# Starting credit for the act_T_filled, y_ready and combined semaphores of the expert loop, with its waits renumbered

A Trainium2 kernel in raw Bass, reviewed for correctness before it was run.

## The reference

~~~python
import jax, jax.numpy as jnp
from jax import lax
import numpy as np
D_MODEL = 1024
BATCH = 1
SEQ = 256
DEPTH = 1
MEM_LEN = 256
MOBA_HEAD_DIM = 64
MOBA_HEADS = (D_MODEL // 2) // MOBA_HEAD_DIM
MOBA_WIDTH = MOBA_HEADS * MOBA_HEAD_DIM
MOBA_BLOCK = 256
MOBA_TOPK = 3
MOBA_Q_CHUNK = 16
GDN_HEAD_DIM = 128
GDN_HEADS = (D_MODEL // 2) // GDN_HEAD_DIM
GDN_WIDTH = GDN_HEADS * GDN_HEAD_DIM
GDN_CONV = 4
GDN_CHUNK = 64
MIX_WIDTH = MOBA_WIDTH + GDN_WIDTH
IN_SPLITS = [MOBA_WIDTH, MOBA_WIDTH, MOBA_WIDTH, 3 * GDN_WIDTH, GDN_WIDTH, GDN_HEADS, GDN_HEADS]
IN_PROJ_WIDTH = sum(IN_SPLITS)
XATTN_HEADS = 4
XATTN_HEAD_DIM = 128
XATTN_WIDTH = XATTN_HEADS * XATTN_HEAD_DIM
N_EXPERTS = 32
TOP_K = 4
D_FF_EXPERT = D_MODEL
SWIGLU_LIMIT = 7.0
SWIGLU_ALPHA = 1.702
MOE_BLOCK = 128
RMS_EPS = 1e-6
kernel_name = 'hybrid_moba_gdn_moe_block'
def rms_norm(x, g):
    xf = x.astype(jnp.float32)
    y = xf * lax.rsqrt(jnp.mean(xf * xf, axis=-1, keepdims=True) + RMS_EPS)
    return (y * g.astype(jnp.float32)).astype(x.dtype)
def l2norm(x):
    xf = x.astype(jnp.float32)
    return (xf * lax.rsqrt(jnp.sum(xf * xf, axis=-1, keepdims=True) + RMS_EPS)).astype(x.dtype)
def split_last(t, sizes):
    return jnp.split(t, np.cumsum(sizes)[:-1].tolist(), axis=-1)
def moba_attention(q, k, v):
    B, S, H, d = q.shape
    s_pad = -(-S // MOBA_BLOCK) * MOBA_BLOCK
    pad = ((0, 0), (0, s_pad - S), (0, 0), (0, 0))
    q, k, v = (jnp.pad(t, pad).transpose(0, 2, 1, 3) for t in (q, k, v))
    nb = s_pad // MOBA_BLOCK
    k_sel_n = min(MOBA_TOPK, nb)
    k_blk = k.reshape(B, H, nb, MOBA_BLOCK, d)
    v_blk = v.reshape(B, H, nb, MOBA_BLOCK, d)
    k_mean = jnp.mean(k_blk.astype(jnp.float32), axis=3)
    gate = jnp.einsum('bhsd,bhnd->bhsn', q.astype(jnp.float32), k_mean)
    q_blk = jnp.arange(s_pad) // MOBA_BLOCK
    past = jnp.arange(nb)[None, :] < q_blk[:, None]
    gate = jnp.where(past[None, None], gate, -jnp.inf)
    _, sel_idx = lax.top_k(gate, k_sel_n)
    sel_valid = jnp.arange(k_sel_n)[None, :] < q_blk[:, None]
    scale = d ** -0.5
    b_ix = jnp.arange(B)[:, None, None, None]
    h_ix = jnp.arange(H)[None, :, None, None]
    def chunk_attend(c):
        start = c * MOBA_Q_CHUNK
        q_c = lax.dynamic_slice_in_dim(q, start, MOBA_Q_CHUNK, axis=2)
        sel_c = lax.dynamic_slice_in_dim(sel_idx, start, MOBA_Q_CHUNK, axis=2)
        valid_c = lax.dynamic_slice_in_dim(sel_valid, start, MOBA_Q_CHUNK, axis=0)
        blk = start // MOBA_BLOCK
        k_own = lax.dynamic_index_in_dim(k_blk, blk, axis=2, keepdims=False)
        v_own = lax.dynamic_index_in_dim(v_blk, blk, axis=2, keepdims=False)
        k_g = k_blk[b_ix, h_ix, sel_c]
        v_g = v_blk[b_ix, h_ix, sel_c]
        s_sel = jnp.einsum('bhqd,bhqkjd->bhqkj', q_c, k_g).astype(jnp.float32) * scale
        s_sel = jnp.where(valid_c[None, None, :, :, None], s_sel, -jnp.inf)
        s_sel = s_sel.reshape(B, H, MOBA_Q_CHUNK, k_sel_n * MOBA_BLOCK)
        q_pos = start + jnp.arange(MOBA_Q_CHUNK)
        k_pos = blk * MOBA_BLOCK + jnp.arange(MOBA_BLOCK)
        s_own = jnp.einsum('bhqd,bhjd->bhqj', q_c, k_own).astype(jnp.float32) * scale
        s_own = jnp.where((k_pos[None, :] <= q_pos[:, None])[None, None], s_own, -jnp.inf)
        p = jax.nn.softmax(jnp.concatenate([s_sel, s_own], axis=-1), axis=-1).astype(v.dtype)
        p_sel = p[..., :k_sel_n * MOBA_BLOCK].reshape(B, H, MOBA_Q_CHUNK, k_sel_n, MOBA_BLOCK)
        p_own = p[..., k_sel_n * MOBA_BLOCK:]
        return (jnp.einsum('bhqkj,bhqkjd->bhqd', p_sel, v_g)
                + jnp.einsum('bhqj,bhjd->bhqd', p_own, v_own))
    out = lax.map(chunk_attend, jnp.arange(s_pad // MOBA_Q_CHUNK))
    out = out.transpose(1, 0, 3, 2, 4).reshape(B, s_pad, H, d)
    return out[:, :S]
def causal_short_conv(x, w):
    S = x.shape[1]
    xp = jnp.pad(x, ((0, 0), (GDN_CONV - 1, 0), (0, 0)))
    return sum(w[j] * xp[:, j:j + S] for j in range(GDN_CONV))
def gated_delta_rule(q, k, v, g, beta):
    B, S, H, dk = q.shape
    dv = v.shape[-1]
    out_dtype = v.dtype
    C = GDN_CHUNK
    N = S // C
    f32 = jnp.float32
    def to_chunks(t):
        t = jnp.moveaxis(t.astype(f32), 2, 1)
        return t.reshape(B, H, N, C, *t.shape[3:])
    q, k, v, g, beta = (to_chunks(t) for t in (q, k, v, g, beta))
    q = q * dk ** -0.5
    g = jnp.cumsum(g, axis=-1)
    idx = jnp.arange(C)
    causal = idx[:, None] >= idx[None, :]
    strict = idx[:, None] > idx[None, :]
    decay = jnp.exp(jnp.where(causal, g[..., :, None] - g[..., None, :], -jnp.inf))
    k_beta = k * beta[..., None]
    a_strict = jnp.where(strict, jnp.einsum('bhnid,bhnjd->bhnij', k_beta, k) * decay, 0.0)
    rhs = jnp.concatenate([v * beta[..., None], k_beta * jnp.exp(g)[..., None]], axis=-1)
    uw = lax.linalg.triangular_solve(a_strict + jnp.eye(C, dtype=f32), rhs,
                                     left_side=True, lower=True, unit_diagonal=True)
    u, w = uw[..., :dv], uw[..., dv:]
    qk = jnp.einsum('bhnid,bhnjd->bhnij', q, k) * decay
    g_last = g[..., -1]
    q_dec = q * jnp.exp(g)[..., None]
    k_dec = k * jnp.exp(g_last[..., None] - g)[..., None]
    xs = tuple(jnp.moveaxis(t, 2, 0) for t in (u, w, qk, q_dec, k_dec, g_last))
    def step(state, inp):
        u_n, w_n, qk_n, qd_n, kd_n, gl_n = inp
        v_new = u_n - jnp.einsum('bhck,bhkv->bhcv', w_n, state)
        o_n = (jnp.einsum('bhck,bhkv->bhcv', qd_n, state)
               + jnp.einsum('bhij,bhjv->bhiv', qk_n, v_new))
        state = state * jnp.exp(gl_n)[..., None, None] + jnp.einsum('bhck,bhcv->bhkv', kd_n, v_new)
        return state, o_n
    _, o = lax.scan(step, jnp.zeros((B, H, dk, dv), f32), xs)
    o = o.transpose(1, 0, 3, 2, 4).reshape(B, S, H, dv)
    return o.astype(out_dtype)
def gated_deltanet(qkv, z, b, a, conv_w, A_log, dt_bias, norm_g):
    B, S, _ = qkv.shape
    qkv = jax.nn.silu(causal_short_conv(qkv, conv_w))
    q, k, v = (t.reshape(B, S, GDN_HEADS, GDN_HEAD_DIM) for t in jnp.split(qkv, 3, axis=-1))
    q, k = l2norm(q), l2norm(k)
    beta = jax.nn.sigmoid(b.astype(jnp.float32))
    g = -jnp.exp(A_log.astype(jnp.float32)) * jax.nn.softplus(a.astype(jnp.float32) + dt_bias.astype(jnp.float32))
    o = gated_delta_rule(q, k, v, g, beta)
    o = rms_norm(o, norm_g) * jax.nn.silu(z).reshape(B, S, GDN_HEADS, GDN_HEAD_DIM)
    return o.reshape(B, S, GDN_WIDTH)
def parallel_mixer(h, w_in, conv_w, A_log, dt_bias, gdn_norm_g, moba_norm_g, w_out):
    B, S, _ = h.shape
    proj = h @ w_in
    mq, mk, mv, gqkv, gz, gb, ga = split_last(proj, IN_SPLITS)
    heads = lambda t: t.reshape(B, S, MOBA_HEADS, MOBA_HEAD_DIM)
    o_moba = moba_attention(heads(mq), heads(mk), heads(mv)).reshape(B, S, MOBA_WIDTH)
    o_moba = rms_norm(o_moba, moba_norm_g)
    o_gdn = gated_deltanet(gqkv, gz, gb, ga, conv_w, A_log, dt_bias, gdn_norm_g)
    return jnp.concatenate([o_moba, o_gdn], axis=-1) @ w_out
def memory_cross_attention(h, m, w_q, w_kv, w_o):
    B, S, _ = h.shape
    M = m.shape[1]
    q = (h @ w_q).reshape(B, S, XATTN_HEADS, XATTN_HEAD_DIM)
    k, v = (t.reshape(B, M, XATTN_HEADS, XATTN_HEAD_DIM) for t in jnp.split(m @ w_kv, 2, axis=-1))
    s = jnp.einsum('bshd,bmhd->bhsm', q, k).astype(jnp.float32) * XATTN_HEAD_DIM ** -0.5
    p = jax.nn.softmax(s, axis=-1).astype(v.dtype)
    o = jnp.einsum('bhsm,bmhd->bshd', p, v).reshape(B, S, XATTN_WIDTH)
    return o @ w_o
def moe_ffn(h, router_w, router_b, w_gate_up, b_gate_up, w_down, b_down):
    B, S, D = h.shape
    T = B * S
    hf = h.reshape(T, D)
    logits = (hf @ router_w + router_b).astype(jnp.float32)
    top_logits, top_idx = lax.top_k(logits, TOP_K)
    gates = jax.nn.softmax(top_logits, axis=-1).astype(h.dtype)
    n_rows = T * TOP_K
    flat_e = top_idx.reshape(-1)
    flat_tok = jnp.arange(n_rows, dtype=jnp.int32) // TOP_K
    flat_gate = gates.reshape(-1)
    order = jnp.argsort(flat_e)
    e_sorted = flat_e[order]
    counts = jnp.bincount(flat_e, length=N_EXPERTS)
    padded = (counts + MOE_BLOCK - 1) // MOE_BLOCK * MOE_BLOCK
    group_start = jnp.cumsum(counts) - counts
    padded_end = jnp.cumsum(padded)
    padded_start = padded_end - padded
    dest = padded_start[e_sorted] + (jnp.arange(n_rows) - group_start[e_sorted])
    n_blocks = -(-n_rows // MOE_BLOCK) + N_EXPERTS
    R = n_blocks * MOE_BLOCK
    row_tok = jnp.zeros((R,), jnp.int32).at[dest].set(flat_tok[order])
    row_gate = jnp.zeros((R,), h.dtype).at[dest].set(flat_gate[order])
    block_expert = jnp.minimum(
        jnp.searchsorted(padded_end, jnp.arange(n_blocks) * MOE_BLOCK, side='right'), N_EXPERTS - 1)
    x_rows = hf[row_tok].reshape(n_blocks, MOE_BLOCK, D)
    def expert_block(args):
        xb, e = args
        gu = xb @ w_gate_up[e] + b_gate_up[e]
        gate, up = gu[..., :D_FF_EXPERT], gu[..., D_FF_EXPERT:]
        gate = jnp.minimum(gate, SWIGLU_LIMIT)
        up = jnp.clip(up, -SWIGLU_LIMIT, SWIGLU_LIMIT)
        act = (up + 1.0) * gate * jax.nn.sigmoid(SWIGLU_ALPHA * gate)
        return act @ w_down[e] + b_down[e]
    y_rows = lax.map(expert_block, (x_rows, block_expert))
    y = jnp.zeros_like(hf).at[row_tok].add(y_rows.reshape(R, D) * row_gate[:, None])
    return y.reshape(B, S, D)
def setup_inputs(seed: int = 0) -> dict:
    key = jax.random.key(seed)
    ks = jax.random.split(key, 32)
    f32 = jnp.float32
    nrm = lambda k, shape, s: jax.random.normal(k, shape, f32) * s
    gain = lambda k, n: 1.0 + 0.01 * jax.random.normal(k, (DEPTH, n), f32)
    L = DEPTH
    dt = jnp.exp(jax.random.uniform(ks[6], (L, GDN_HEADS), f32, np.log(1e-3), np.log(1e-1)))
    return {
        'x': nrm(ks[0], (BATCH, SEQ, D_MODEL), 1.0),
        'mem': nrm(ks[1], (BATCH, MEM_LEN, D_MODEL), 1.0),
        'norm_mix_g': gain(ks[2], D_MODEL),
        'w_in': nrm(ks[3], (L, D_MODEL, IN_PROJ_WIDTH), D_MODEL ** -0.5),
        'gdn_conv_w': nrm(ks[4], (L, GDN_CONV, 3 * GDN_WIDTH), GDN_CONV ** -0.5),
        'gdn_A_log': jnp.log(jax.random.uniform(ks[5], (L, GDN_HEADS), f32, 1.0, 16.0)),
        'gdn_dt_bias': dt + jnp.log(-jnp.expm1(-dt)),
        'gdn_norm_g': gain(ks[7], GDN_HEAD_DIM),
        'moba_norm_g': gain(ks[8], MOBA_WIDTH),
        'w_out': nrm(ks[9], (L, MIX_WIDTH, D_MODEL), MIX_WIDTH ** -0.5),
        'norm_xattn_g': gain(ks[10], D_MODEL),
        'norm_mem_g': gain(ks[11], D_MODEL),
        'xattn_w_q': nrm(ks[12], (L, D_MODEL, XATTN_WIDTH), D_MODEL ** -0.5),
        'xattn_w_kv': nrm(ks[13], (L, D_MODEL, 2 * XATTN_WIDTH), D_MODEL ** -0.5),
        'xattn_w_o': nrm(ks[14], (L, XATTN_WIDTH, D_MODEL), XATTN_WIDTH ** -0.5),
        'norm_ffn_g': gain(ks[15], D_MODEL),
        'router_w': nrm(ks[16], (L, D_MODEL, N_EXPERTS), D_MODEL ** -0.5),
        'router_b': nrm(ks[17], (L, N_EXPERTS), 0.01),
        'w_gate_up': nrm(ks[18], (L, N_EXPERTS, D_MODEL, 2 * D_FF_EXPERT), D_MODEL ** -0.5),
        'b_gate_up': nrm(ks[19], (L, N_EXPERTS, 2 * D_FF_EXPERT), 0.01),
        'w_down': nrm(ks[20], (L, N_EXPERTS, D_FF_EXPERT, D_MODEL), D_FF_EXPERT ** -0.5),
        'b_down': nrm(ks[21], (L, N_EXPERTS, D_MODEL), 0.01),
        'final_norm_g': 1.0 + 0.01 * jax.random.normal(ks[22], (D_MODEL,), f32),
    }
def reference(x, mem, norm_mix_g, w_in, gdn_conv_w, gdn_A_log, gdn_dt_bias, gdn_norm_g,
              moba_norm_g, w_out, norm_xattn_g, norm_mem_g, xattn_w_q, xattn_w_kv, xattn_w_o,
              norm_ffn_g, router_w, router_b, w_gate_up, b_gate_up, w_down, b_down, final_norm_g):
    for l in range(DEPTH):
        x = x + parallel_mixer(rms_norm(x, norm_mix_g[l]), w_in[l], gdn_conv_w[l], gdn_A_log[l],
                               gdn_dt_bias[l], gdn_norm_g[l], moba_norm_g[l], w_out[l])
        x = x + memory_cross_attention(rms_norm(x, norm_xattn_g[l]), rms_norm(mem, norm_mem_g[l]),
                                       xattn_w_q[l], xattn_w_kv[l], xattn_w_o[l])
        x = x + moe_ffn(rms_norm(x, norm_ffn_g[l]), router_w[l], router_b[l], w_gate_up[l],
                        b_gate_up[l], w_down[l], b_down[l])
    return rms_norm(x, final_norm_g)
_drawn_inputs = setup_inputs
def setup_inputs(seed=0):
    import zlib
    import numpy as np
    out = dict(_drawn_inputs(seed))
    spreads = {}
    factors = {'gdn_norm_g': 5.091,
     'moba_norm_g': 2.737,
     'norm_xattn_g': 8.0,
     'norm_mem_g': 8.0,
     'b_gate_up': 64.0,
     'b_down': 64.0,
     'final_norm_g': 180.434,
     'norm_ffn_g': 8.0,
     'router_b': 27.005}
    for name, (base, spread) in spreads.items():
        noise = np.random.default_rng([zlib.crc32(name.encode()), seed]).standard_normal(out[name].shape)
        drawn = base * np.exp(spread * noise) if base else spread * noise
        out[name] = __import__('jax').numpy.asarray(drawn.astype(out[name].dtype))
    for name, factor in factors.items():
        out[name] = (out[name] * factor).astype(out[name].dtype)
    return out
~~~

## The kernel before

This version passed the check below.

Parts that the change does not touch are left out, as marked.

~~~python
from contextlib import ExitStack
import numpy as np
import concourse.bass as bass
from concourse import mybir
F32 = mybir.dt.float32
BF16 = mybir.dt.bfloat16
I32 = mybir.dt.int32
U32 = mybir.dt.uint32
ALU = mybir.AluOpType
ACT = mybir.ActivationFunctionType
AX = mybir.AxisListType
P = 128
HALF = 64
D_MODEL = 1024
SEQ = 256
TILES = SEQ // P
KB = D_MODEL // P
GH = 4
MH = 8
MHD = 64
CHUNK = 64
LEVELS = 6
E = 32
TOPK = 4
SLOTS = 64
PASSES = SEQ // SLOTS
PAIRS = E // 2
RING = 6
SLOT = 4096
PAIR_CHUNKS = 12
PICKS = PAIRS + 1
EPS = 1e-6
NEG = -1.0e30
LIMIT = 7.0
GATHER_BANK, GATED_BANK, GATE_BANK, UP_BANK, ACT_T_BANK, Y_BANK = (0, 5), 6, (1, 3), (2, 4), (0, 5), 6
COMBINE_BANK = {1: 1, 0: 3}
ALPHA = 1.702
W_ORDER = ["gdn_k", "gdn_q", "gdn_v", "moba_q", "moba_k", "moba_v", "gdn_z", "mem_k", "mem_v",
           "out_a", "out_b", "x_q", "x_o"]
PRE = len(W_ORDER)
ROWS = {"mix": 0, "mem": 8, "xattn": 16, "ffn": 24, "moba": 32, "gdn": 36, "conv": 37}
N_ROWS = 37 + 4 * 12
JOBS = ["const_cols", "x_T0", "x_T1", "mem_T0", "mem_T1", "gdn_k", "gdn_q", "gdn_v", "gdn_ba",
        "moba_q", "moba_k", "moba_v", "tok_k", "tok_q", "tok_v", "gdn_z", "mem_k", "mem_v",
        "cum_g", "row_g", "k_T", "q_T", "kk", "qk", "swap0"]
_MOBA = [f"{s}{h}" for h in range(4) for s in ("score", "probs_T", "pv")]
# ... lines 47 to 58 left out
JOB = {name: n for n, name in enumerate(JOBS)}
def bass_hybrid_block(nc, x, mem, norm_mix_g, w_in, gdn_conv_w, gdn_A_log, gdn_dt_bias, gdn_norm_g,
                      moba_norm_g, w_out, norm_xattn_g, norm_mem_g, xattn_w_q, xattn_w_kv, xattn_w_o,
                      norm_ffn_g, router_w, router_b, w_gate_up, b_gate_up, w_down, b_down, final_norm_g, out):
    with ExitStack() as ctx:
        sems = {}
        def S(name):
            if name not in sems:
                sems[name] = ctx.enter_context(nc.semaphore(name))
            return sems[name]
        ring = ctx.enter_context(nc.sbuf_tensor("ring", [P, RING * SLOT], F32))
        work = ctx.enter_context(nc.sbuf_tensor("work", [P, 27136], F32))
        small = ctx.enter_context(nc.sbuf_tensor("small", [P, 1440], F32))
# ... lines 72 to 80 left out
        QKT, MQ, MK, MV, OM, KM, VM, PP, PT = 17408, 18432, 20480, 21504, 22528, 23552, 24576, 25600, 26368
# ... lines 82 to 157 left out
        iota_s = tiny(SLOTS)
        before = tiny(P, BF16)
        ones = tiny(P, BF16)
        ss, rstd = tiny(TILES), tiny(TILES)
# ... lines 162 to 197 left out
        ps = ctx.enter_context(nc.psum_tensor("ps", [P, 4096], F32))
# ... lines 199 to 243 left out
        def _(sp):
# ... lines 245 to 253 left out
            for n, name in enumerate(W_ORDER):
# ... lines 255 to 258 left out
                sp.dma_start(slot(s).rearrange("p (k n) -> p k n", n=src.shape[2]), src) \
                    .then_inc(S(f"slot_loaded{s}"), 16)
            def load_pair(i, before):
                gu = [w_gate_up[0, bass.ds(2 * i + k, 1)].rearrange("e (k p) n -> p (e k) n", p=P) for k in range(2)]
                dn = [w_down[0, bass.ds(2 * i + k, 1)].rearrange("e (k p) n -> p (e k) n", p=P) for k in range(2)]
                for c in range(PAIR_CHUNKS):
# ... lines 265 to 267 left out
                    else:
                        src = dn[(c - 8) // 2][:, 4 * (c % 2):4 * (c % 2) + 4, :]
                    sp.wait_ge(S(f"slot_free{s}"), 2 * before + use)
                    sp.dma_start(slot(s).rearrange("p (k n) -> p k n", n=src.shape[2]), src) \
                        .then_inc(S(f"slot_loaded{s}"), 16)
# ... lines 273 to 285 left out
        def _(pool):
# ... lines 287 to 302 left out
            nc.gpsimd.iota(iota_s, pattern=[[1, SLOTS]], base=0, channel_multiplier=0,
                           allow_small_or_imprecise_dtypes=True).then_inc(S("iota_ready"), 1)
            own(pool, nc.gpsimd.memset(before, 1.0), "pool_step")
            nc.gpsimd.affine_select(out=before, in_=before, compare_op=ALU.is_gt, fill=0.0, base=0,
                                    pattern=[[1, P]], channel_multiplier=-1).then_inc(S("before_ready"), 1)
            nc.gpsimd.memset(ones, 1.0).then_inc(S("before_ready"), 1)
# ... lines 309 to 330 left out
        def _(act):
# ... lines 332 to 392 left out
            evacuate("mem_k", km_T, pair("mem_k").rearrange("p (b n) -> p b n", n=SEQ))
            evacuate("mem_v", vm_sb, halves("mem_v"))
            root(r16, "l2_sums", 1, "l2_root")
            drained(act, "cum_g")
            nc.scalar.activation(e_g, g_cum, ACT.Exp).then_inc(S("e_g_ready"), 1)
            act.wait_ge(S("decay_args"), 1)
            nc.scalar.activation(decay, decay, ACT.Exp, scale=-1.0).then_inc(S("decay_ready"), 1)
            nc.scalar.activation(decay_T, decay_T, ACT.Exp).then_inc(S("decay_ready"), 1)
            nc.scalar.activation(k_decay, k_decay, ACT.Exp).then_inc(S("decay_ready"), 1)
            nc.scalar.activation(e_last, e_last, ACT.Exp).then_inc(S("decay_ready"), 1)
            evacuate("k_T", k_T, blocks("k_T"))
            evacuate("q_T", q_T, blocks("q_T"))
            def moba_probs(hp):
                act.wait_ge(S("moba_bias"), hp + 1)
                for h in range(2):
                    n = 2 * (2 * hp + h)
                    nc.scalar.activation(m_p[:, h, 0:P], m_p[:, h, 0:P], ACT.Exp, bias=m_bias[:, 2 * h:2 * h + 1],
                                         scale=MHD ** -0.5, accum_out=m_sum[:, n:n + 1])
                    last = nc.scalar.activation(m_p[:, h, P:384], m_p[:, h, P:384], ACT.Exp,
                                                bias=m_bias[:, 2 * h + 1:2 * h + 2], scale=MHD ** -0.5,
                                                accum_out=m_sum[:, n + 1:n + 2])
                last.then_inc(S("moba_exp"), 1)
            for name in JOBS[JOB["swap0"] + 1:JOB["u"]]:
                if name.startswith("score"):
                    moba_probs(int(name[-1]))
                elif name.startswith("probs_T"):
                    filled(act, name)
                    drain_done(nc.scalar.copy(m_pT, halves(name)[:, :, 0:384]), name)
                elif name.startswith("swap"):
                    evacuate(name, swap, blocks(name))
            evacuate("u", u_sb, blocks("u"))
            evacuate("w_T", w_T, blocks("w_T"))
            root(ss, "moba_mean", 1, "moba_root")
            evacuate("intra0", o_gdn[:, 0:4, :], blocks("intra0")[:, 0:4, :])
            evacuate("intra1", o_gdn[:, 4:8, :], blocks("intra1")[:, 0:4, :])
            root(r16[:, 0:8], "gdn_mean", 1, "gdn_root")
            act.wait_ge(S("gdn_gated"), 1)
            act.dma_start(router_sb, router_w[0].rearrange("(k p) n -> p k n", p=P)).then_inc(S("router_loaded"), 16)
            act.dma_start(router_bias, router_b[0].partition_broadcast(P)).then_inc(S("router_loaded"), 16)
            for t in range(TILES):
                drained(act, f"mix_out{t}")
            squares(x_sb, xn, ss, "x1_squared")
            root(rstd, "x1_mean", 1, "x1_root")
            evacuate("x_q", xq_T, pair("x_q").rearrange("p (b n) -> p b n", n=SEQ))
            for t in range(TILES):
                act.wait_ge(S("x_bias_ready"), t + 1)
                filled(act, f"x_score{t}")
                sc = pair(f"x_score{t}").rearrange("p (b n) -> p b n", n=SEQ)
                for h in range(GH):
                    last = nc.scalar.activation(x_p[t][:, h, :], sc[:, h, :], ACT.Exp,
                                                bias=x_bias[:, 4 * t + h:4 * t + h + 1], scale=P ** -0.5,
                                                accum_out=x_sum[:, 4 * t + h:4 * t + h + 1])
                drain_done(last, f"x_score{t}")
            evacuate("x_pv", oT[:, 0:4, :], pair("x_pv").rearrange("p (b n) -> p b n", n=SEQ))
            for t in range(TILES):
                drained(act, f"x_out{t}")
            squares(x_sb, xn, ss, "x2_squared")
            root(rstd, "x2_mean", 1, "x2_root")
            act.wait_ge(S("top_bias_ready"), 1)
            for t in range(TILES):
                nc.scalar.activation(top_e[:, t, 0:TOPK], top8[:, t, 0:TOPK], ACT.Exp, bias=top_bias[:, t:t + 1],
                                     accum_out=top_s[:, t:t + 1]).then_inc(S("top_exp"), 1)
            def expert(n, b):
                act.wait_ge(S("gate_clipped"), n)
                nc.scalar.activation(sig_sb, gate_sb, ACT.Sigmoid, scale=ALPHA).then_inc(S("gate_sigmoid"), 1)
                act.wait_ge(S("act_T_filled"), n)
                nc.scalar.copy(act_T, bank(b).rearrange("p (b n) -> p b n", n=P)).then_inc(S("act_T_ready"), 1)
            def expert_pairs(base):
                with act.Fori(0, PAIRS) as i:
                    expert(act.snap(base + 2 * i + 1), ACT_T_BANK[0])
                    expert(act.snap(base + 2 * i + 2), ACT_T_BANK[1])
            expert_pairs(0)
            act.wait_ge(S("count_ready"), 1)
            most = act.value_load(count_i[0:1, 0:1], min_val=0, max_val=SEQ)
            with act.Fori(1, PASSES) as r:
                with act.If(most > r * SLOTS):
                    expert_pairs(r * E)
            act.dma_start(final_gain, final_norm_g.partition_broadcast(P)).then_inc(S("final_gain_loaded"), 16)
            act.wait_ge(S("x_final"), 1)
            squares(x_sb, out_sb, ss, "x3_squared")
            root(rstd, "x3_mean", 1, "x3_root")
        @block.vector
        def _(v):
            def step(ins):
                own(v, ins, "dve_step")
            v.wait_ge(S("indices_ready"), 1)
            p_row, p_col, j_sh, i_sh, i_bit, j_f, i_f, b_f = idx_tiles()
            for l in range(LEVELS):
                nc.vector.tensor_single_scalar(i_sh[:, l:l + 1], p_col, l, ALU.logical_shift_right) \
                    .then_inc(S("dve_step"), 1)
            steps["dve_step"] = LEVELS
            v.wait_ge(S("dve_step"), LEVELS)
            step(nc.vector.tensor_single_scalar(i_bit, i_sh, 1, ALU.bitwise_and))
            nc.vector.tensor_copy(i_f, i_sh)
            step(nc.vector.tensor_copy(b_f, i_bit))
            for l in range(LEVELS):
                step(nc.vector.tensor_single_scalar(j_sh, p_row, l, ALU.logical_shift_right))
                step(nc.vector.tensor_copy(j_f, j_sh))
                step(nc.vector.tensor_scalar(j_f, j_f, i_f[:, l:l + 1], -1.0, ALU.subtract, ALU.is_equal))
                step(nc.vector.tensor_scalar(level_mask[:, l, :], j_f, b_f[:, l:l + 1], None, ALU.mult))
            def mean(acc, dst, n, after, count, name):
                v.wait_ge(S(after), count)
                nc.vector.tensor_scalar(dst, acc, 1.0 / n, EPS, ALU.mult, ALU.add).then_inc(S(name), 1)
            def invert(dst, after, count=1):
                v.wait_ge(S(after), count)
                step(nc.vector.reciprocal(dst, dst))
            def normalise(dst, src, r, name):
                for t in range(TILES):
                    nc.vector.tensor_scalar(dst[:, t, :], src[:, t, :], r[:, t:t + 1], None, ALU.mult) \
                        .then_inc(S(name), 1)
            def gained_T(name, dst, t, gain):
                filled(v, name)
                drain_done(nc.vector.tensor_tensor(
                    dst[:, :, t * P:(t + 1) * P], blocks(name),
                    spread(cols[:, ROWS[gain]:ROWS[gain] + KB], P), ALU.mult), name)
            mean(ss, rstd, D_MODEL, "x_squared", TILES, "x_mean")
            filled(v, "const_cols")
            drain_done(nc.vector.tensor_copy(cols, pair("const_cols")[:, 0:N_ROWS]), "const_cols")
            drained(v, "const_cols")
            invert(rstd, "x_root")
            normalise(xn, x_sb, rstd, "xn_ready")
            mean(mem_ss, mem_rstd, D_MODEL, "mem_squared", TILES, "mem_mean")
            gained_T("x_T0", hT, 0, "mix")
            gained_T("x_T1", hT, 1, "mix")
            invert(mem_rstd, "mem_root")
            normalise(mem_sb, mem_sb, mem_rstd, "memn_ready")
            gained_T("mem_T0", memT, 0, "mem")
            gained_T("mem_T1", memT, 1, "mem")
            for n, name in enumerate(("gdn_k", "gdn_q", "gdn_v")):
                filled(v, name)
                src = pair(name).rearrange("p (b n) -> p b n", n=SEQ)
# ... lines 524 to 759 left out
            for t in range(TILES):
                step(nc.vector.max(top8[:, t, :], logits[:, t, :]))
                step(nc.vector.max_index(top_i[:, t, :], top8[:, t, :], logits[:, t, :]))
            nc.vector.tensor_scalar(top_bias, top8[:, :, 0], -1.0, None, ALU.mult).then_inc(S("top_bias_ready"), 1)
            step(nc.vector.tensor_copy(top_f, top_i))
            for t in range(TILES):
                for j in range(TOPK):
                    ins = nc.vector.tensor_scalar(hit[:, TOPK * t + j, :], iota_e, top_f[:, t, j:j + 1], None,
                                                  ALU.is_equal)
            step(ins)
            h4 = hit.rearrange("p (t j) e -> p t j e", j=TOPK)
            step(nc.vector.tensor_tensor(chosen, h4[:, :, 0, :], h4[:, :, 1, :], ALU.add))
            step(nc.vector.tensor_tensor(chosen, chosen, h4[:, :, 2, :], ALU.add))
            step(nc.vector.tensor_tensor(chosen, chosen, h4[:, :, 3, :], ALU.add))
            nc.vector.tensor_copy(chosen_b, chosen).then_inc(S("chosen_ready"), 1)
            v.wait_ge(S("top_exp"), TILES)
            step(nc.vector.reciprocal(top_s, top_s))
            step(nc.vector.tensor_tensor(top_w[:, :, 0:TOPK], top_e[:, :, 0:TOPK], spread(top_s, TOPK), ALU.mult))
            for t in range(TILES):
                step(nc.vector.tensor_scalar(gates[:, t, 0:E], hit[:, TOPK * t, :], top_w[:, t, 0:1], None, ALU.mult))
                for j in range(1, TOPK):
                    step(nc.vector.scalar_tensor_tensor(gates[:, t, 0:E], hit[:, TOPK * t + j, :],
                                                        top_w[:, t, j:j + 1], gates[:, t, 0:E], ALU.mult, ALU.add))
            step(nc.vector.memset(gates[:, :, E:E + 2], 0.0))
            step(nc.vector.memset(slot_m[:, :, E:E + 2], 0.0))
            filled(v, "slots")
            drain_done(nc.vector.scalar_tensor_tensor(
                slot_m[:, :, 0:E], pair("slots")[:, 0:TILES * E].rearrange("p (t e) -> p t e", e=E), 1.0, chosen,
                ALU.add, ALU.mult), "slots")
            drained(v, "slots")
            step(nc.vector.tensor_scalar(slot_m, slot_m, 1.0, None, ALU.subtract))
            filled(v, "count")
            drain_done(nc.vector.tensor_reduce(count_max, pair("count")[:, 0:E], AX.X, ALU.max), "count")
            drained(v, "count")
            nc.vector.tensor_copy(count_i, count_max).then_inc(S("count_ready"), 1)
            v.wait_ge(S("count_ready"), 1)
            v.wait_ge(S("part_no_ready"), 3)
            v.wait_ge(S("iota_ready"), 1)
            def pick_pair(i):
                for k in range(2):
                    for t in range(TILES):
                        ins = nc.vector.tensor_scalar(pick[k][:, t, :], iota_s, slot_m[:, t, bass.ds(2 * i + k, 1)],
                                                      None, ALU.is_equal)
                ins.then_inc(S("picked"), 1)
                for t in range(TILES):
                    for q, k in enumerate((0, 1, 0)):
                        ins = nc.vector.tensor_scalar(
                            pick_gated[:, t, SLOTS * q:SLOTS * q + SLOTS], iota_s,
                            slot_m[:, t, bass.ds(2 * i + k, 1)], gates[:, t, bass.ds(2 * i + k, 1)],
                            ALU.is_equal, ALU.mult)
                ins.then_inc(S("gated_picked"), 1)
            def choose_pair(done):
                for k in range(2):
                    nc.vector.tensor_scalar(choose[0:96, k, :], part_no[0:96].to_broadcast([96, SLOTS]),
                                            expert_no[0:96], float(k), ALU.subtract, ALU.is_equal) \
                        .then_inc(S("expert_chosen"), 1)
                nc.vector.tensor_scalar(expert_no[0:96], expert_no[0:96], 2.0, None, ALU.add) \
                    .then_inc(S("expert_stepped"), 1)
            def gathered(k, n):
                v.wait_ge(S("gather_filled"), n)
                nc.vector.tensor_tensor(xg_T[k], bank(GATHER_BANK[k]).rearrange("p (b n) -> p b n", n=SLOTS),
                                        spread(cols[:, ROWS["ffn"]:ROWS["ffn"] + KB], SLOTS), ALU.mult) \
                    .then_inc(S("gathered"), 1)
            def swiglu(k, n):
                v.wait_ge(S("gate_up_filled"), n)
                v.wait_ge(S("act_T_filled"), n - 1)
                nc.vector.tensor_scalar(gate_sb, bank(GATE_BANK[k]), LIMIT, None, ALU.min) \
                    .then_inc(S("gate_clipped"), 1)
                nc.vector.tensor_scalar(up_sb, bank(UP_BANK[k]), LIMIT, -LIMIT, ALU.min, ALU.max) \
                    .then_inc(S("up_clipped"), 1)
                v.wait_ge(S("gate_clipped"), n)
                v.wait_ge(S("up_clipped"), n)
                nc.vector.scalar_tensor_tensor(up_sb, up_sb, 1.0, gate_sb, ALU.add, ALU.mult) \
                    .then_inc(S("up_gated"), 1)
                v.wait_ge(S("up_gated"), n)
                v.wait_ge(S("gate_sigmoid"), n)
                nc.vector.tensor_tensor(up_sb, up_sb, sig_sb, ALU.mult).then_inc(S("act_ready"), 1)
            def expert_pass(r):
                first = 2 * PICKS * r
                nc.vector.memset(expert_no[0:96], 0.0).then_inc(S("expert_reset"), 1)
                v.wait_ge(S("expert_reset"), r + 1)
                v.wait_ge(S("slots_moved"), r)
                pick_pair(0)
                choose_pair(0)
                gathered(0, v.snap(first + 1))
                gathered(1, v.snap(first + 2))
                with v.Fori(0, PAIRS) as i:
                    n = v.snap(r * E + 2 * i + 1)
                    m = v.snap(r * E + 2 * i + 2)
                    before = v.snap(r * PAIRS + i)
                    v.wait_ge(S("gated_T_filled"), before + 1)
                    nc.vector.tensor_copy(g_T, bank(GATED_BANK).rearrange("p (a b) -> p a b", b=SEQ)) \
                        .then_inc(S("gated_T_ready"), 1)
                    swiglu(0, n)
                    swiglu(1, m)
                    pick_pair(i + 1)
                    v.wait_ge(S("down_filled"), m)
                    nc.vector.tensor_copy(y_sb, ps[:, 512 * Y_BANK:512 * Y_BANK + 1024].rearrange(
                        "p (a b) -> p a b", b=512)).then_inc(S("y_ready"), 1)
                    v.wait_ge(S("expert_stepped"), PICKS * r + i + 1)
                    choose_pair(i + 1)
                    gathered(0, v.snap(first + 2 * i + 3))
                    gathered(1, v.snap(first + 2 * i + 4))
                    for k, t in enumerate((1, 0)):
                        v.wait_ge(S("combine_filled"), 2 * before + k + 1)
                        b = COMBINE_BANK[t]
                        nc.vector.tensor_tensor(x_sb[:, t, :], x_sb[:, t, :], ps[:, 512 * b:512 * b + 1024],
                                                ALU.add).then_inc(S("combined"), 1)
                        v.wait_ge(S("combined"), 2 * before + k + 1)
                nc.vector.tensor_scalar(slot_m, slot_m, float(SLOTS), None, ALU.subtract) \
                    .then_inc(S("slots_moved"), 1)
            expert_pass(0)
            most = v.value_load(count_i[0:1, 0:1], min_val=0, max_val=SEQ)
            with v.Fori(1, PASSES) as r:
                with v.If(most > r * SLOTS):
                    expert_pass(r)
            nc.vector.memset(count_max, 0.0).then_inc(S("x_final"), 1)
            mean(ss, rstd, D_MODEL, "x3_squared", TILES, "x3_mean")
            invert(rstd, "x3_root")
            v.wait_ge(S("final_gain_loaded"), 16)
            for t in range(TILES):
                nc.vector.scalar_tensor_tensor(out_sb[:, t, :], x_sb[:, t, :], rstd[:, t:t + 1], final_gain,
                                               ALU.mult, ALU.mult).then_inc(S("out_ready"), 1)
        @block.tensor
        def _(pe):
            def turn(name, dst, src, n_in=P):
                return nc.tensor.transpose(dst, src, ident[0:n_in, 0:n_in])
            def turn_tokens(name, src, after, count):
                take(pe, name)
                pe.wait_ge(S(after), count)
                t = int(name[-1])
                for k in range(KB):
                    last = turn(name, blocks(name)[:, k, :], src[:, t, k * P:(k + 1) * P])
                fill_done(last, name)
            def project_T(name, moving):
                take(pe, name)
                weights_landed(pe, name)
                w = weights(name).rearrange("p (k n) -> p k n", n=512)
                for b in range(4):
                    for k in range(KB):
                        last = nc.tensor.matmul(pair(name)[:, SEQ * b:SEQ * b + SEQ], w[:, k, b * P:(b + 1) * P],
                                                moving[:, k, :], start=(k == 0), stop=(k == KB - 1))
                return last
            def project(name, still):
                take(pe, name)
                weights_landed(pe, name)
                w = weights(name).rearrange("p (k n) -> p k n", n=512)
                for t in range(TILES):
                    for k in range(KB):
                        last = nc.tensor.matmul(halves(name)[:, t, :], still[:, k, t * P:(t + 1) * P], w[:, k, :],
                                                start=(k == 0), stop=(k == KB - 1))
                return last
            pe.wait_ge(S("ident_ready"), 1)
            take(pe, "const_cols")
            pe.wait_ge(S("rows_loaded"), 16 * len(ROWS))
            fill_done(turn("const_cols", pair("const_cols")[:, 0:N_ROWS], rows[0:N_ROWS, :], N_ROWS), "const_cols")
            for t in range(TILES):
                turn_tokens(f"x_T{t}", xn, "xn_ready", TILES)
            for t in range(TILES):
                turn_tokens(f"mem_T{t}", mem_sb, "memn_ready", TILES)
            def projection(name, form, operand):
                last = form(name, operand)
                fill_done(last, name)
                pe.wait_ge(S(f"pair_filled{JOB[name] % 4}"), JOB[name] // 4 + 1)
                pe.sem_inc(S(f"slot_free{W_ORDER.index(name) % RING}"), 1)
            for t in range(TILES):
                drained(pe, f"x_T{t}")
            for name in ("gdn_k", "gdn_q", "gdn_v"):
                projection(name, project_T, hT)
            take(pe, "gdn_ba")
            pe.wait_ge(S("w_ba_loaded"), 16)
            for t in range(TILES):
                for k in range(KB):
                    last = nc.tensor.matmul(halves("gdn_ba")[:, t, 0:8], hT[:, k, t * P:(t + 1) * P], w_ba[:, k, :],
                                            start=(k == 0), stop=(k == KB - 1))
            fill_done(last, "gdn_ba")
            projection("moba_q", project_T, hT)
# ... lines 937 to 1071 left out
            for w in ("out_a", "out_b"):
                pe.sem_inc(S(f"slot_free{W_ORDER.index(w) % RING}"), 1)
            for t in range(TILES):
                turn_tokens(f"x_hT{t}", xn, "x1_normed", TILES)
# ... lines 1076 to 1115 left out
            filled(pe, "x_out1")
            pe.sem_inc(S(f"slot_free{W_ORDER.index('x_o') % RING}"), 1)
            for t in range(TILES):
                turn_tokens(f"f_T{t}", xn, "x2_normed", TILES)
# ... lines 1120 to 1130 left out
            take(pe, "slots")
            mm(pair("slots")[:, 0:E], before, chosen_b[:, 0, :])
            nc.tensor.matmul(pair("slots")[:, E:2 * E], ones, chosen_b[:, 0, :], start=True, stop=False)
            fill_done(nc.tensor.matmul(pair("slots")[:, E:2 * E], before, chosen_b[:, 1, :],
                                       start=False, stop=True), "slots")
            take(pe, "count")
            for t in range(TILES):
                last = nc.tensor.matmul(pair("count")[:, 0:E], ones, chosen_b[:, t, :],
                                        start=(t == 0), stop=(t == TILES - 1))
            fill_done(last, "count")
            for name in JOBS[-4:]:
                drained(pe, name)
            pe.wait_ge(S("biases_ready"), 1)
            def gather(k, n):
                dst = bank(GATHER_BANK[k])
                for b in range(KB):
                    for s in range(3):
                        for t in range(TILES):
                            last = nc.tensor.matmul(dst[:, SLOTS * b:SLOTS * b + SLOTS],
                                                    split[s][:, t, b * P:(b + 1) * P], pick[k][:, t, :],
                                                    start=(s == 0 and t == 0), stop=(s == 2 and t == TILES - 1))
                last.then_inc(S("gather_filled"), 1)
            low, high = slice(0, HALF), slice(HALF, P)
            def gate_up(k, before):
                for c in range(4):
                    s, use = ring_use(4 * k + c)
                    pe.wait_ge(S(f"slot_loaded{s}"), 32 * before + 16 * (use + 1))
                    w = slot(s).rearrange("p (k n) -> p k n", n=2 * D_MODEL)
                    for kk in range(2):
                        kb = 2 * c + kk
                        for q, (b, p) in enumerate(((GATE_BANK[k], low), (GATE_BANK[k], high),
                                                    (UP_BANK[k], low), (UP_BANK[k], high))):
                            last = nc.tensor.matmul(bank(b)[p], xg_T[k][:, kb, :], w[:, kk, 512 * q:512 * q + 512],
                                                    start=(kb == 0), stop=False)
                    last.then_inc(S(f"slot_free{s}"), 1)
                for q, (b, p) in enumerate(((GATE_BANK[k], low), (GATE_BANK[k], high),
                                            (UP_BANK[k], low), (UP_BANK[k], high))):
                    last = nc.tensor.matmul(bank(b)[p], choose[0:96, k, :], bias_hi[0:96, 512 * q:512 * q + 512],
                                            start=False, stop=True)
                last.then_inc(S("gate_up_filled"), 1)
            def act_turned(k, n):
                pe.wait_ge(S("act_ready"), n)
                for b in range(4):
                    last = turn("", bank(ACT_T_BANK[k])[:, P * b:P * b + P], up_sb[:, P * b:P * b + P])
                last.then_inc(S("act_T_filled"), 1)
            def down(k, n, before):
                pe.wait_ge(S("act_T_ready"), n)
                places = ((0, low), (1, high)) if k == 0 else ((0, high), (1, low))
                for c in range(2):
                    s, use = ring_use(8 + 2 * k + c)
                    pe.wait_ge(S(f"slot_loaded{s}"), 32 * before + 16 * (use + 1))
                    w = slot(s).rearrange("p (k n) -> p k n", n=D_MODEL)
                    for b in range(4):
                        for q, (y, p) in enumerate(places):
                            last = nc.tensor.matmul(bank(Y_BANK + y)[p], act_T[:, b, HALF * c:HALF * c + HALF],
                                                    w[:, b, 512 * q:512 * q + 512],
                                                    start=(c == 0 and b == 0), stop=False)
                    last.then_inc(S(f"slot_free{s}"), 1)
                for q, (y, p) in enumerate(places):
                    last = nc.tensor.matmul(bank(Y_BANK + y)[p], choose[0:96, k, :],
                                            bias_hi[0:96, 2048 + 512 * q:2560 + 512 * q], start=False, stop=True)
                last.then_inc(S("down_filled"), 1)
            def expert_pass(r):
                pe.wait_ge(S("picked"), PICKS * r + 1)
                gather(0, 0)
                gather(1, 0)
                with pe.Fori(0, PAIRS) as i:
                    before = pe.snap(r * PAIRS + i)
                    n = pe.snap(r * E + 2 * i + 1)
                    m = pe.snap(r * E + 2 * i + 2)
                    pe.wait_ge(S("gated_picked"), PICKS * r + i + 1)
                    pe.wait_ge(S("y_ready"), before)
                    for o in range(2):
                        for t in range(TILES):
                            last = turn("", bank(GATED_BANK)[:, SEQ * o + P * t:SEQ * o + P * t + P],
                                        pick_gated[:, t, HALF * o:HALF * o + P])
                    last.then_inc(S("gated_T_filled"), 1)
                    pe.wait_ge(S("gathered"), 2 * PICKS * r + 2 * i + 1)
                    pe.wait_ge(S("expert_chosen"), 2 * PICKS * r + 2 * i + 2)
                    pe.wait_ge(S("combined"), 2 * before)
                    gate_up(0, before)
                    pe.wait_ge(S("gathered"), 2 * PICKS * r + 2 * i + 2)
                    gate_up(1, before)
                    act_turned(0, n)
                    pe.wait_ge(S("gated_T_ready"), before + 1)
                    down(0, n, before)
                    act_turned(1, m)
                    down(1, m, before)
                    pe.wait_ge(S("picked"), PICKS * r + i + 2)
                    gather(0, 0)
                    gather(1, 0)
                    pe.wait_ge(S("y_ready"), before + 1)
                    for t in (1, 0):
                        b = COMBINE_BANK[t]
                        for q in range(2):
                            last = nc.tensor.matmul(bank(b + q), g_T[:, q, P * t:P * t + P], y_sb[:, q, :],
                                                    start=True, stop=True)
                        last.then_inc(S("combine_filled"), 1)
            expert_pass(0)
            pe.wait_ge(S("count_ready"), 1)
            most = pe.value_load(count_i[0:1, 0:1], min_val=0, max_val=SEQ)
            with pe.Fori(1, PASSES) as r:
                with pe.If(most > r * SLOTS):
                    expert_pass(r)
_INS = ["x", "mem", "norm_mix_g", "w_in", "gdn_conv_w", "gdn_A_log", "gdn_dt_bias", "gdn_norm_g", "moba_norm_g",
        "w_out", "norm_xattn_g", "norm_mem_g", "xattn_w_q", "xattn_w_kv", "xattn_w_o", "norm_ffn_g", "router_w",
        "router_b", "w_gate_up", "b_gate_up", "w_down", "b_down", "final_norm_g"]
_OUTS = [((1, SEQ, D_MODEL), "float32")]
def kernel(**inputs):
    import concourse.bacc as bacc
    from concourse.bass_utils import run_bass_kernel_spmd
    nc = bacc.Bacc("TRN2", target_bir_lowering=False, num_devices=1)
    arrays, args = {}, []
    for name in _INS:
        a = np.ascontiguousarray(inputs[name])
        arrays[f"in_{name}"] = a
        args.append(nc.dram_tensor(f"in_{name}", a.shape, mybir.dt.from_np(a.dtype), kind="ExternalInput").ap())
    for i, (shape, dtype) in enumerate(_OUTS):
        args.append(nc.dram_tensor(f"out_{i}", shape, mybir.dt.from_np(np.dtype(dtype)), kind="ExternalOutput").ap())
    bass_hybrid_block(nc, *args)
    r = run_bass_kernel_spmd(nc, [arrays], core_ids=[0])
    return r.results[0]["out_0"]
~~~

## The change

The three semaphores that guard buffer reuse in the mixture-of-experts loop each receive one increment before the first pass, standing for a buffer that is free at the start. Every wait on these semaphores rises by one to match. The first trip then waits for a real credit instead of for zero, and later trips keep the same producer and consumer distances as before. No data movement or arithmetic changes.

~~~diff
--- before.py
+++ after.py
@@ -454,9 +454,9 @@
                                      accum_out=top_s[:, t:t + 1]).then_inc(S("top_exp"), 1)
             def expert(n, b):
                 act.wait_ge(S("gate_clipped"), n)
                 nc.scalar.activation(sig_sb, gate_sb, ACT.Sigmoid, scale=ALPHA).then_inc(S("gate_sigmoid"), 1)
-                act.wait_ge(S("act_T_filled"), n)
+                act.wait_ge(S("act_T_filled"), n + 1)
                 nc.scalar.copy(act_T, bank(b).rearrange("p (b n) -> p b n", n=P)).then_inc(S("act_T_ready"), 1)
             def expert_pairs(base):
                 with act.Fori(0, PAIRS) as i:
                     expert(act.snap(base + 2 * i + 1), ACT_T_BANK[0])
@@ -821,9 +821,9 @@
                                         spread(cols[:, ROWS["ffn"]:ROWS["ffn"] + KB], SLOTS), ALU.mult) \
                     .then_inc(S("gathered"), 1)
             def swiglu(k, n):
                 v.wait_ge(S("gate_up_filled"), n)
-                v.wait_ge(S("act_T_filled"), n - 1)
+                v.wait_ge(S("act_T_filled"), n)
                 nc.vector.tensor_scalar(gate_sb, bank(GATE_BANK[k]), LIMIT, None, ALU.min) \
                     .then_inc(S("gate_clipped"), 1)
                 nc.vector.tensor_scalar(up_sb, bank(UP_BANK[k]), LIMIT, -LIMIT, ALU.min, ALU.max) \
                     .then_inc(S("up_clipped"), 1)
@@ -864,11 +864,13 @@
                         v.wait_ge(S("combine_filled"), 2 * before + k + 1)
                         b = COMBINE_BANK[t]
                         nc.vector.tensor_tensor(x_sb[:, t, :], x_sb[:, t, :], ps[:, 512 * b:512 * b + 1024],
                                                 ALU.add).then_inc(S("combined"), 1)
-                        v.wait_ge(S("combined"), 2 * before + k + 1)
+                        v.wait_ge(S("combined"), 2 * before + k + 2)
                 nc.vector.tensor_scalar(slot_m, slot_m, float(SLOTS), None, ALU.subtract) \
                     .then_inc(S("slots_moved"), 1)
+            v.sem_inc(S("y_ready"), 1)
+            v.sem_inc(S("combined"), 1)
             expert_pass(0)
             most = v.value_load(count_i[0:1, 0:1], min_val=0, max_val=SEQ)
             with v.Fori(1, PASSES) as r:
                 with v.If(most > r * SLOTS):
@@ -1198,17 +1200,17 @@
                     before = pe.snap(r * PAIRS + i)
                     n = pe.snap(r * E + 2 * i + 1)
                     m = pe.snap(r * E + 2 * i + 2)
                     pe.wait_ge(S("gated_picked"), PICKS * r + i + 1)
-                    pe.wait_ge(S("y_ready"), before)
+                    pe.wait_ge(S("y_ready"), before + 1)
                     for o in range(2):
                         for t in range(TILES):
                             last = turn("", bank(GATED_BANK)[:, SEQ * o + P * t:SEQ * o + P * t + P],
                                         pick_gated[:, t, HALF * o:HALF * o + P])
                     last.then_inc(S("gated_T_filled"), 1)
                     pe.wait_ge(S("gathered"), 2 * PICKS * r + 2 * i + 1)
                     pe.wait_ge(S("expert_chosen"), 2 * PICKS * r + 2 * i + 2)
-                    pe.wait_ge(S("combined"), 2 * before)
+                    pe.wait_ge(S("combined"), 2 * before + 1)
                     gate_up(0, before)
                     pe.wait_ge(S("gathered"), 2 * PICKS * r + 2 * i + 2)
                     gate_up(1, before)
                     act_turned(0, n)
@@ -1218,15 +1220,16 @@
                     down(1, m, before)
                     pe.wait_ge(S("picked"), PICKS * r + i + 2)
                     gather(0, 0)
                     gather(1, 0)
-                    pe.wait_ge(S("y_ready"), before + 1)
+                    pe.wait_ge(S("y_ready"), before + 2)
                     for t in (1, 0):
                         b = COMBINE_BANK[t]
                         for q in range(2):
                             last = nc.tensor.matmul(bank(b + q), g_T[:, q, P * t:P * t + P], y_sb[:, q, :],
                                                     start=True, stop=True)
                         last.then_inc(S("combine_filled"), 1)
+            pe.sem_inc(S("act_T_filled"), 1)
             expert_pass(0)
             pe.wait_ge(S("count_ready"), 1)
             most = pe.value_load(count_i[0:1, 0:1], min_val=0, max_val=SEQ)
             with pe.Fori(1, PASSES) as r:
~~~

## The check

The check is the build for the chip, then a run in the instruction-level simulator with its race detector on. The run must end, and the outputs must be finite and agree with the reference within bounds. The ways it can end:

A. it passes
B. a data race: two accesses to the same memory (SBUF, PSUM or DRAM) that nothing orders, a PSUM bank conflict among them
C. a semaphore race: a wait that different increments can meet, or an increment or clear that is not ordered with a wait and can change what the wait sees
D. deadlock or hang: instructions wait on each other for ever, whether the build finds the cycle, the simulator stops, or the run times out
E. NaN or inf turns up in an output or on the way
F. wrong values: finite, but they differ from the reference by more than the check allows
G. a read of memory that was never written or still holds another tile's data, or an access out of bounds
H. the build refuses the kernel: no space, an operand or instruction that the hardware rules do not allow, or a check of the builder such as low-precision accumulation
I. the chip stops the program with an error

## The review, before the run

The change touches three counters and no operands, so the risks are a missed wait, a wrong offset, a circular start, or a semaphore whose increments are no longer ordered.

**act_T_filled.** The increments are `pe.sem_inc(S("act_T_filled"), 1)` and one per `act_turned`, so the count is n + 1 after the n-th turn.
- ACT waits for `n + 1`, so it copies the bank only after turn n.
- `swiglu` waits for `n`, meaning turn n-1 has finished reading `up_sb`. For n = 1 the credit alone meets it. For n = 2 it needs the credit and turn 1.
- Turn 2 cannot meet ACT's first wait. It needs `act_ready` 2, which needs `gate_sigmoid` 2, which ACT issues only after that wait.

**y_ready.** The count is 1 + copies of `y_sb`.
- At the top of a trip PE waits for `before + 1`, so the previous copy has left bank 6 before the gated transposes overwrite it.
- Before the combine PE waits for `before + 2`, which includes this trip's copy. In trip 0 the values are 1 and 2; at the start of pass 1, with before = 16, they are 17 and 18.
- An unshifted second wait would have let the combine read a stale `y_sb`, but it was shifted.

**combined.** The count is 1 + additions.
- PE waits for `2 * before + 1` before `gate_up` reuses banks 1 to 4. That is 1 in trip 0, 3 in trip 1 and 33 at pass 1, matching two additions per trip.
- Vector waits for `2 * before + k + 2` after each addition: 2 and 3 in trip 0. Its own latest addition is therefore complete before `x_sb` is used again and before the `x_final` memset.

**Missed waits.** In the shown code these names occur in ACT `expert`, Vector `swiglu` and `expert_pass`, and PE `act_turned` and `expert_pass`. All six waits moved by exactly one. The parts left out cover setup, weight loading and earlier stages. The shown `load_pair` waits on `slot_free`, and the output path uses `out_ready`. A hidden wait is unlikely.

**Start-up cycle.** PE waits on `y_ready` and `combined` credits, which Vector posts before its `expert_pass(0)`. Vector waits on the `act_T_filled` credit, which PE posts before its own. Neither credit sits behind a wait on the other's loop body, so no cycle forms.

**Semaphore ordering.** This is the place that deserves the least trust, because a standalone increment and instruction-attached increments now share a semaphore. The Trainium skill's PSUM page warns that a sequencer-only increment does not prove that earlier engine work completed. Here the credit stands for no earlier work: the old first waits were for zero.
- PE must see the `y_ready` credit before it can reach `down_filled`, and only then can Vector's copy increment.
- PE must see the `combined` credit before `gate_up`, and the first addition comes after `combine_filled`.
- Vector must see the `act_T_filled` credit before `act_ready`, and PE's first turn waits on that.

Each credit is therefore causally before the first attached increment, and no wait has two possible suppliers. The passing kernel already mixes both kinds on `slot_free`.

**Passes 1 to 3.** The credits lie outside `expert_pass`, so they are given once. `most > r * SLOTS` is monotone in r, so executed passes form a prefix and the absolute counts stay aligned.

**Build.** `pe.sem_inc` is already used. `n + 1`, `before + 2` and `2 * before + k + 2` have the same form as existing wait operands such as `before + 1` and `n - 1`. Register demand hardly changes.

**Data, shapes and numerics.** Bank reuse (`GATED_BANK` and `Y_BANK`, both 6; gate, up and combine on 1 to 4; gather and act_T on 0 and 5) has the same ordering as before. No dtype, index or initialisation changes.

Chances: A 93%, B 1%, C 3%, D 1.5%, E 0.2%, F 0.4%, G 0.2%, H 0.6%, I 0.1%.

Forecast: A.

## The result

The version passed the check.

## Which parts matter

Each of these was run through the same check:

- the change without its part at lines 458 to 458 (from `act.wait_ge(S("act_T_filled"), n)`) of the kernel before: failed with a data race ("PsumBankConflict: PSUM bank conflict (core 0): PE WRITE(ps) and the earlier Activation READ(ps) both use PSUM bank 0, partitions 0-31, and nothing orders them: the earlier instruction is Activation instruction #98 and engine PE is only synchronized with Activation instructions through #97. Two engines may not access one 2048-byte PSUM bank within the same 32-partition quadrant at the same time, reads included and whether or not their bytes overlap (here partitions 0-127 on Activation and 0-127 on PE): the bank is one single-ported RAM per partition and t")
- the change without its part at lines 868 to 871 (from `v.wait_ge(S("combined"), 2 * before + k + 1)`) of the kernel before: deadlocked ("DeadlockException: Deadlock detected! / simulate(): machine quiescent with 15 timeline(s) still parked — deadlock: /   core 0 I-1116: parked on SemWait { wait: SyncWait { sync_type: semaphore, id: 210, ant_name: Some("gated_T_filled"), wait_mode: sem_ge_reg, wait_value: None, wait_reg: Some("DVE_tmp_1113") }, receive_overhead_ns: 7 }")
- the change without its part at lines 1222 to 1229 (from `pe.wait_ge(S("y_ready"), before + 1)`) of the kernel before: deadlocked ("DeadlockException: Deadlock detected! / simulate(): machine quiescent with 16 timeline(s) still parked — deadlock: /   core 0 I-1125: parked on SemWait { wait: SyncWait { sync_type: semaphore, id: 179, ant_name: Some("act_T_filled"), wait_mode: sem_ge_reg, wait_value: None, wait_reg: Some("DVE_tmp_1121") }, receive_overhead_ns: 7 }")

## Why

The change adds one credit to each of three semaphores and raises every shown wait on them by one. All distances between producer and consumer stay the same. Three runs with a part left out show that several of these lines are load-bearing. One of those runs isolates a single wait; the other two each drop a wait together with one or two credits.

**ACT's copy out of bank 0 or 5.** The count of `act_T_filled` is 1 after `pe.sem_inc(S("act_T_filled"), 1)` and n + 1 after turn n. `act.wait_ge(S("act_T_filled"), n + 1)` therefore puts the copy after turn n.
- With the old operand `n`, the credit alone meets the wait for n = 1, so the copy may run before the transpose it should follow.
- PE reaches that transpose through `act_ready`, which orders it behind `gate_sigmoid` but not behind the copy.
- The run without this line failed with `PsumBankConflict` on bank 0 between a PE write and an earlier Activation read. That fits the copy with `ACT_T_BANK[0]`, because this wait is the only thing that run changed.

**The Vector credits.** In trip 0, PE waits for `y_ready` at `before + 1`, which is 1, ahead of the transposes that carry `gated_T_filled`. In Vector's code, `v.wait_ge(S("gated_T_filled"), before + 1)` comes before the `y_sb` copy that increments `y_ready`.
- Without the two Vector `sem_inc` lines, PE waits for `y_ready` from a copy that Vector cannot reach. Vector waits for `gated_T_filled` from transposes that PE cannot reach.
- That run deadlocked, and the printed waiter is parked on `gated_T_filled`.

**The PE credit.** `swiglu` waits for `act_T_filled` at n, which is 1 for the first expert, before any of its arithmetic. PE's first attached increment follows `pe.wait_ge(S("act_ready"), n)` in `act_turned`, and `act_ready` is the last line of `swiglu`. Without the credit each waits for the other. The run deadlocked with a waiter on `act_T_filled`.

**Why the credits race with no increment.** The two deadlocks, read with the code, show that PE's first wait on `y_ready` and Vector's first wait on `act_T_filled` cannot be met by loop work. Only the credit meets them, and the first attached increment lies behind that wait. By the code the same holds for `combined`: `gate_up` comes before `combine_filled`, and the additions follow that. The mixture of a standalone increment with attached ones passed the race detector.

**Later trips and passes.** The credits stand outside `expert_pass`, so they are given once. After 16 trips `y_ready` is 17 and `combined` is 33. Pass 1 starts with before = 16 and waits for 17 and 33.

**What is not settled.** No listed run isolates the `swiglu` wait, either `y_ready` wait alone, or either `combined` wait alone.
- By the code, an unshifted `swiglu` wait would let `up_sb` be rewritten while the previous turn may still read it (not run).
- An unshifted `combined` wait on PE would leave the second addition, on banks 3 and 4, unordered with `gate_up(1)` (not run).
- An unshifted second `y_ready` wait, with the credits kept, would let the combine run ahead of its own `y_sb` copy (not run).
- The `y_ready` wait at the top of a trip repeats the value that the previous trip ended on, i + 2 for trip i + 1. Beyond trip 0 it appears to add no ordering (not run).

Whether passes 1 to 3 ran with this input is not shown.

## On a chip

The check does not show that the three semaphores hold zero when the kernel starts on a chip, and the credits depend on that; nothing shown settles it. The Trainium skill's PSUM page says a sequencer-only increment does not prove that earlier engine work has finished, but by the code these credits stand for no earlier work.

## The review in hindsight

The forecast was right. The deciding step was tabulating each count as one plus the attached increments and checking the shown waits for the first trip, with PE's `y_ready` and `combined` waits also worked out at the start of pass 1. "ACT waits for `n + 1`, so it copies the bank only after turn n" is the ordering whose removal produced the bank conflict. The section on semaphore ordering argued that each credit must be seen before the first attached increment can happen. For `y_ready` and `act_T_filled`, the two deadlocks confirm that dependence.

One point was left unexamined. The review gives the top-of-trip `y_ready` wait as what clears bank 6 for the transposes. From trip 1 on, the wait at the end of the previous trip already requires the same value, so that line carries less weight than the review implies. This did not affect the forecast.

## What to carry to other kernels

When a semaphore gains a starting credit, list every wait on it across all engines and check that each rises by the same amount. Here one unshifted wait let a reader start ahead of its writer and ended in a PSUM bank conflict, and leaving out credits while waits expected them ended in deadlock. Then confirm that the credit is given once, outside the repeated pass, where the counts run on across passes as here, that a standalone credit stands for no earlier engine work that has not been waited for, and, where a wait counts the credit alone, that the credit is ordered before the first attached increment, as here, where that increment lies behind a wait that only the credit can meet.
